# A change to a kernel

A Trainium2 kernel in Tile. Each change is traced through the code before it is run; then its result is given, and at the end why.

## The reference

~~~python
import math
import jax, jax.numpy as jnp
from jax import lax
import numpy as np
D_MODEL = 1024
BATCH = 1
SEQ = 512
DEPTH = 2
GRID_W = 64
ROPE_THETA = 10000.0
Q_BLOCK = 128
CHUNK = 128
LN_EPS = 1e-5
A_HEADS = 4
A_QK_DIM = 32
A_V_DIM = 64
A_WIDTH = A_HEADS * A_V_DIM
B_HEADS = 8
B_KV_HEADS = 2
B_HEAD_DIM = 64
B_GROUP = B_HEADS // B_KV_HEADS
B_WIDTH = B_HEADS * B_HEAD_DIM
C_GROUPS = 4
C_GROUP_DIM = 64
C_WIDTH = C_GROUPS * C_GROUP_DIM
MIX_WIDTH = A_WIDTH + B_WIDTH + C_WIDTH
A_QK_COLS = A_HEADS * 2 * A_QK_DIM
B_KV_COLS = B_KV_HEADS * B_HEAD_DIM
IN_SPLITS = (A_QK_COLS, A_QK_COLS, A_WIDTH, B_WIDTH, B_KV_COLS, B_KV_COLS, C_WIDTH, C_WIDTH)
IN_COLS = sum(IN_SPLITS)
IN_OFFSETS = tuple(int(o) for o in np.cumsum(IN_SPLITS)[:-1])
FFN_HIDDEN = -(-8 * D_MODEL // (3 * 256)) * 256
DEEPNORM_ALPHA = (2 * DEPTH) ** 0.25
DEEPNORM_BETA = (8 * DEPTH) ** -0.25
kernel_name = 'hymba_style_diffattn_gqa_axial_gmlp_deepnorm_encoder'
def layer_norm(x, g, b):
    xf = x.astype(jnp.float32)
    mu = jnp.mean(xf, axis=-1, keepdims=True)
    var = jnp.mean(jnp.square(xf - mu), axis=-1, keepdims=True)
    return ((xf - mu) * lax.rsqrt(var + LN_EPS) * g.astype(jnp.float32) + b.astype(jnp.float32)).astype(x.dtype)
def rms_norm(x, g):
    xf = x.astype(jnp.float32)
    ms = jnp.mean(jnp.square(xf), axis=-1, keepdims=True)
    return (xf * lax.rsqrt(ms + LN_EPS) * g.astype(jnp.float32)).astype(x.dtype)
def rope_cos_sin(pos, dim):
    inv = 1.0 / (ROPE_THETA ** (jnp.arange(0, dim, 2, dtype=jnp.float32) / dim))
    ang = pos.astype(jnp.float32)[:, None] * inv[None, :]
    ang = jnp.concatenate([ang, ang], axis=-1)
    return jnp.cos(ang), jnp.sin(ang)
def rotate_half(x):
    x1, x2 = jnp.split(x, 2, axis=-1)
    return jnp.concatenate([-x2, x1], axis=-1)
def apply_rope(x, cos, sin):
    shape = (cos.shape[0],) + (1,) * (x.ndim - 3) + (cos.shape[1],)
    cos = cos.reshape(shape)
    sin = sin.reshape(shape)
    return (x * cos + rotate_half(x) * sin).astype(x.dtype)
def apply_axial_rope(x, cos_r, sin_r, cos_c, sin_c):
    x_row, x_col = jnp.split(x, 2, axis=-1)
    return jnp.concatenate([apply_rope(x_row, cos_r, sin_r), apply_rope(x_col, cos_c, sin_c)], axis=-1)
def sweep_query_blocks(fn, q):
    bsz, s = q.shape[:2]
    nb = s // Q_BLOCK
    qb = jnp.moveaxis(q.reshape((bsz, nb, Q_BLOCK) + q.shape[2:]), 1, 0)
    out = lax.map(fn, qb)
    out = jnp.moveaxis(out, 0, 1)
    return out.reshape((bsz, s) + out.shape[3:])
def diff_attention(q, k, v, lam):
    scale = A_QK_DIM ** -0.5
    def block(qb):
        s = jnp.einsum('bqhcd,bkhcd->bhcqk', qb, k).astype(jnp.float32) * scale
        p = jax.nn.softmax(s, axis=-1)
        w = (p[:, :, 0] - lam * p[:, :, 1]).astype(v.dtype)
        return jnp.einsum('bhqk,bkhd->bqhd', w, v)
    return sweep_query_blocks(block, q)
def gqa_attention(q, k, v):
    scale = B_HEAD_DIM ** -0.5
    def block(qb):
        s = jnp.einsum('bqhgd,bkhd->bhgqk', qb, k).astype(jnp.float32) * scale
        p = jax.nn.softmax(s, axis=-1).astype(v.dtype)
        return jnp.einsum('bhgqk,bkhd->bqhgd', p, v)
    return sweep_query_blocks(block, q)
def chunked_spatial_gating(u, v, w_s, b_s, g, beta):
    bsz, s, _ = v.shape
    v = layer_norm(v, g, beta)
    vc = v.reshape(bsz, s // CHUNK, CHUNK, C_GROUPS, C_GROUP_DIM)
    mixed = jnp.einsum('gpq,bnqgd->bnpgd', w_s, vc) + b_s.T[None, None, :, :, None]
    return u * mixed.reshape(bsz, s, C_WIDTH)
def setup_inputs(seed: int = 0) -> dict:
    key = jax.random.key(seed)
    ks = jax.random.split(key, 20)
    nrm = jax.random.normal
    f32 = jnp.float32
    def gain(k, shape):
        return 1.0 + 0.02 * nrm(k, shape, f32)
    def bias(k, shape):
        return 0.02 * nrm(k, shape, f32)
    return {
        'x': nrm(ks[0], (BATCH, SEQ, D_MODEL), f32),
        'w_in': nrm(ks[1], (DEPTH, D_MODEL, IN_COLS), f32) * D_MODEL ** -0.5,
        'w_out': nrm(ks[2], (DEPTH, MIX_WIDTH, D_MODEL), f32) * (MIX_WIDTH ** -0.5 * DEEPNORM_BETA),
        'lam_qk': 0.1 * nrm(ks[3], (DEPTH, 4, A_QK_DIM), f32),
        'a_subln_g': gain(ks[4], (DEPTH, A_V_DIM)),
        'b_q_norm_g': gain(ks[5], (DEPTH, B_HEAD_DIM)),
        'b_k_norm_g': gain(ks[6], (DEPTH, B_HEAD_DIM)),
        'c_ln_g': gain(ks[7], (DEPTH, C_WIDTH)),
        'c_ln_b': bias(ks[8], (DEPTH, C_WIDTH)),
        'c_w_s': nrm(ks[9], (DEPTH, C_GROUPS, CHUNK, CHUNK), f32) * CHUNK ** -0.5,
        'c_b_s': gain(ks[10], (DEPTH, C_GROUPS, CHUNK)),
        'ln1_g': gain(ks[11], (DEPTH, D_MODEL)),
        'ln1_b': bias(ks[12], (DEPTH, D_MODEL)),
        'w_gate': nrm(ks[13], (DEPTH, D_MODEL, FFN_HIDDEN), f32) * D_MODEL ** -0.5,
        'w_up': nrm(ks[14], (DEPTH, D_MODEL, FFN_HIDDEN), f32) * D_MODEL ** -0.5,
        'w_down': nrm(ks[15], (DEPTH, FFN_HIDDEN, D_MODEL), f32) * (FFN_HIDDEN ** -0.5 * DEEPNORM_BETA),
        'ln2_g': gain(ks[16], (DEPTH, D_MODEL)),
        'ln2_b': bias(ks[17], (DEPTH, D_MODEL)),
    }
def reference(x, w_in, w_out, lam_qk, a_subln_g, b_q_norm_g, b_k_norm_g, c_ln_g, c_ln_b,
              c_w_s, c_b_s, ln1_g, ln1_b, w_gate, w_up, w_down, ln2_g, ln2_b):
    bsz, s, _ = x.shape
    rows = s // GRID_W
    t = jnp.arange(s, dtype=jnp.int32)
    row_id = jnp.repeat(jnp.arange(rows, dtype=jnp.int32), GRID_W)
    col_id = jnp.tile(jnp.arange(GRID_W, dtype=jnp.int32), rows)
    cos_a, sin_a = rope_cos_sin(t, A_QK_DIM)
    cos_r, sin_r = rope_cos_sin(row_id, B_HEAD_DIM // 2)
    cos_c, sin_c = rope_cos_sin(col_id, B_HEAD_DIM // 2)
    for l in range(DEPTH):
        lam_init = 0.8 - 0.6 * math.exp(-0.3 * l)
        h = jnp.einsum('bsd,de->bse', x, w_in[l])
        a_q, a_k, a_v, b_q, b_k, b_v, c_u, c_v = jnp.split(h, IN_OFFSETS, axis=-1)
        a_q = apply_rope(a_q.reshape(bsz, s, A_HEADS, 2, A_QK_DIM), cos_a, sin_a)
        a_k = apply_rope(a_k.reshape(bsz, s, A_HEADS, 2, A_QK_DIM), cos_a, sin_a)
        a_v = a_v.reshape(bsz, s, A_HEADS, A_V_DIM)
        lq = lam_qk[l].astype(jnp.float32)
        lam = jnp.exp(jnp.sum(lq[0] * lq[1])) - jnp.exp(jnp.sum(lq[2] * lq[3])) + lam_init
        a_o = diff_attention(a_q, a_k, a_v, lam)
        a_o = (rms_norm(a_o, a_subln_g[l]) * (1.0 - lam_init)).reshape(bsz, s, A_WIDTH)
        b_q = rms_norm(b_q.reshape(bsz, s, B_KV_HEADS, B_GROUP, B_HEAD_DIM), b_q_norm_g[l])
        b_q = apply_axial_rope(b_q, cos_r, sin_r, cos_c, sin_c)
        b_k = rms_norm(b_k.reshape(bsz, s, B_KV_HEADS, B_HEAD_DIM), b_k_norm_g[l])
        b_k = apply_axial_rope(b_k, cos_r, sin_r, cos_c, sin_c)
        b_v = b_v.reshape(bsz, s, B_KV_HEADS, B_HEAD_DIM)
        b_o = gqa_attention(b_q, b_k, b_v).reshape(bsz, s, B_WIDTH)
        c_o = chunked_spatial_gating(jax.nn.gelu(c_u), jax.nn.gelu(c_v),
                                     c_w_s[l], c_b_s[l], c_ln_g[l], c_ln_b[l])
        mix = jnp.einsum('bse,ed->bsd', jnp.concatenate([a_o, b_o, c_o], axis=-1), w_out[l])
        x = layer_norm(DEEPNORM_ALPHA * x + mix, ln1_g[l], ln1_b[l])
        hid = jax.nn.silu(jnp.einsum('bsd,df->bsf', x, w_gate[l])) * jnp.einsum('bsd,df->bsf', x, w_up[l])
        ffn = jnp.einsum('bsf,fd->bsd', hid, w_down[l])
        x = layer_norm(DEEPNORM_ALPHA * x + ffn, ln2_g[l], ln2_b[l])
    return x
_drawn_inputs = setup_inputs
def setup_inputs(seed=0):
    import zlib
    import numpy as np
    out = dict(_drawn_inputs(seed))
    spreads = {}
    factors = {'lam_qk': 4.083,
     'a_subln_g': 8.0,
     'b_q_norm_g': 8.0,
     'b_k_norm_g': 8.0,
     'c_ln_g': 8.0,
     'c_ln_b': 8.0,
     'c_b_s': 8.0}
    for name, (base, spread) in spreads.items():
        noise = np.random.default_rng([zlib.crc32(name.encode()), seed]).standard_normal(out[name].shape)
        drawn = base * np.exp(spread * noise) if base else spread * noise
        out[name] = __import__('jax').numpy.asarray(drawn.astype(out[name].dtype))
    for name, factor in factors.items():
        out[name] = (out[name] * factor).astype(out[name].dtype)
    return out
~~~

## The kernel

This version passes the check below.

~~~python
import math
import os
import numpy as np
import concourse.bacc as bacc
import concourse.bass as bass
import concourse.tile as tile
from concourse import mybir
from concourse.bass_utils import run_bass_kernel_spmd
from concourse.masks import make_identity
F32 = mybir.dt.float32
F32R = mybir.dt.float32r
AF = mybir.ActivationFunctionType
ALU = mybir.AluOpType
AX = mybir.AxisListType
PSUM = bass.MemoryType.PSUM
SPLIT = False
P = 128
D = 1024
T = 512
NT = T // P
DEPTH = 2
FFN = 2816
NF = FFN // P
KD = D // P
EPS = 1e-5
ALPHA = (2 * DEPTH) ** 0.25
NTAIL = 4
def r(ap):
    return ap.bitcast(F32R)
class Trunk:
    def __init__(self, nc, tc, dram, pool, psum):
        self.nc, self.tc, self.d = nc, tc, dram
        sb = lambda name, n: pool.tile([P, n], F32, name=name)
        self.X = sb("X", NT * D).rearrange("p (t d) -> p t d", t=NT)
        ns = 2 if SPLIT else 1
        self.XT = sb("XT", ns * KD * T)
        self.GB = sb("GB", 2 * D)
        self.HT = sb("HT", 22 * 1024)
        self.nring = 12
        self.RING = sb("RING", self.nring * 1024)
        self.SG = sb("SG", 2 * T)
        self.ident = sb("ident", P)
        self.tabs = sb("tabs", 4 * NT * 64)
        self.st = sb("st", 768)
        self.banks = [psum.tile([P, T], F32, name=f"bank{i}") for i in range(8)]
        make_identity(nc, self.ident)
        st = self.st
        self.mhalf = st[:, 0:32]
        nc.vector.memset(self.mhalf, -0.5)
        tab = self.tabs.rearrange("p (a t d) -> p a t d", a=4, t=NT)
        self.cosA, self.sinA, self.cosB, self.sinB = (tab[:, i] for i in range(4))
        kt = lambda t, i: t[:, i * KD * T:(i + 1) * KD * T].rearrange("p (k t) -> p k t", k=KD)
        self.xT = [kt(self.XT, i) for i in range(ns)]
        self.mixT = [kt(self.HT, i) for i in range(ns)]
        base = 8 * 1024
        ht = lambda off, n: self.HT[:, base + off:base + off + n]
        self.qkA = ht(0, 2048).rearrange("p (a t) -> p a t", a=4)
        self.qTB = ht(2048, 2048).rearrange("p (a t) -> p a t", a=4)
        self.kTB = ht(4096, 512)
        self.V = ht(4608, 1536).rearrange("p (t d) -> p t d", t=NT)
        self.W = [ht(6144 + 2048 * i, 2048).rearrange("p (k q) -> p k q", k=NT) for i in range(2)]
        self.uv = ht(6144, 2048).rearrange("p (t d) -> p t d", t=NT)
        self.vn = ht(8192, 1024).rearrange("p (t d) -> p t d", t=NT)
        self.co = ht(9216, 1024).rearrange("p (t d) -> p t d", t=NT)
        self.E = ht(10240, 4096)
        lo = KD * T if SPLIT else 0
        if SPLIT:
            self.t1 = [self.HT[:, 2048 + 512 * i:2048 + 512 * (i + 1)] for i in range(2)]
            self.t2 = [self.HT[:, 3072 + 512 * i:3072 + 512 * (i + 1)] for i in range(2)]
            self.sq = [self.HT[:, 6144 + 512 * i:6144 + 512 * (i + 1)] for i in range(2)]
        else:
            self.t1 = [self.HT[:, 4096 + 512 * i:4096 + 512 * (i + 1)] for i in range(2)]
            self.t2 = [self.HT[:, 5120 + 512 * i:5120 + 512 * (i + 1)] for i in range(2)]
            self.sq = [self.HT[:, 6144 + 512 * i:6144 + 512 * (i + 1)] for i in range(2)]
        self.queue = []
        self.issued = 0
        self.ring = [self.RING[:, i * 1024:(i + 1) * 1024] for i in range(self.nring)]
    def mm(self, out, lhs, rhs, start, stop):
        nc = self.nc
        if not SPLIT:
            nc.tensor.matmul(out, lhs[0], rhs[0], start=start, stop=stop)
            return
        lh, ll = r(lhs[0]), r(lhs[1])
        rh, rl = r(rhs[0]), r(rhs[1])
        nc.tensor.matmul(out, lh, rh, start=start, stop=False)
        nc.tensor.matmul(out, lh, rl, start=False, stop=False)
        nc.tensor.matmul(out, ll, rh, start=False, stop=stop)
    def put(self, dst, src):
        nc = self.nc
        if not SPLIT:
            nc.scalar.copy(out=dst[0], in_=src)
            return
        nc.scalar.copy(out=r(dst[0]), in_=src)
        nc.vector.tensor_tensor(out=r(dst[1]), in0=src, in1=dst[0], op=ALU.subtract)
    def load(self, src, slots):
        nc = self.nc
        if not SPLIT:
            nc.sync.dma_start(out=slots[0], in_=src)
            return [slots[0]]
        hi, lo = slots
        nc.sync.dma_start(out=lo, in_=src)
        nc.scalar.copy(out=r(hi), in_=lo)
        nc.vector.tensor_tensor(out=r(lo), in0=lo, in1=hi, op=ALU.subtract)
        return [hi, lo]
def build(nc, tc, d, ctx_pools):
    pool, psum = ctx_pools
    k = Trunk(nc, tc, d, pool, psum)
    NS = 2 if SPLIT else 1
    X, xT, mixT, B, st, ident = k.X, k.xT, k.mixT, k.banks, k.st, k.ident
    ACT, DVE, POOL, PE, SYNC = nc.scalar, nc.vector, nc.gpsimd, nc.tensor, nc.sync
    stp = [32]
    def small(n):
        if stp[0] + n > st.shape[1]:
            stp[0] = 32
        a = st[:, stp[0]:stp[0] + n]
        stp[0] += n
        return a
    def rsqrt(out, src, n):
        POOL.tensor_tensor(out=out, in0=src, in1=k.mhalf[:, 0:n], op=ALU.pow)
    order = []
    for l in range(DEPTH):
        for p in range(4):
            for i in range(4):
                order.append(("in", l, p, i))
        for i in (0, 1, 2, 3, 4, 5, 6, 7):
            order.append(("out", l, i))
        for j in range(NF):
            order.append(("gu", l, j, 0))
            order.append(("gu", l, j, 1))
        for j in range(NF):
            order.append(("dn", l, j))
    src = {}
    for key in order:
        if key[0] == "in":
            src[key] = d["w_in"][key[1], key[2], key[3]]
        elif key[0] == "out":
            src[key] = d["w_out"][key[1], key[2]]
        elif key[0] == "gu":
            src[key] = d["w_gu"][key[1], key[2], key[3]]
        else:
            src[key] = d["w_dn"][key[1], key[2]]
    free = list(range(k.nring))
    held = {}
    nxt = [0]
    def prefetch():
        while nxt[0] < len(order) and len(free) >= NS:
            key = order[nxt[0]]
            nxt[0] += 1
            s = [free.pop(0) for _ in range(NS)]
            held[key] = (k.load(src[key], [k.ring[i] for i in s]), s)
    def need(key):
        if key not in held:
            prefetch()
        return held[key][0]
    def done(key):
        free.extend(held.pop(key)[1])
        prefetch()
    def layer_norm_into(tb, src_fn, first, g, b):
        pass
    def residual(tb, banks, scale):
        for n in range(2):
            xs = X[:, tb, n * T:(n + 1) * T]
            if scale is None:
                DVE.tensor_tensor(out=xs, in0=xs, in1=banks[n], op=ALU.add)
            else:
                DVE.scalar_tensor_tensor(out=xs, in0=xs, scalar=scale, in1=banks[n], op0=ALU.mult, op1=ALU.add)
    def layer_norm(tb):
        bs = small(12).rearrange("p (a c) -> p a c", a=2)
        for n in range(2):
            DVE.bn_stats(out=bs[:, n], in_=X[:, tb, n * T:(n + 1) * T])
        mv = small(2)
        DVE.bn_aggr(out=mv, in_=bs)
        ve = small(1)
        DVE.tensor_scalar_add(out=ve, in0=mv[:, 1:2], scalar1=EPS)
        rs = small(1)
        rsqrt(rs, ve, 1)
        xs = X[:, tb]
        DVE.scalar_tensor_tensor(out=xs, in0=xs, scalar=mv[:, 0:1], in1=k.GB[:, 0:D], op0=ALU.subtract, op1=ALU.mult)
        DVE.scalar_tensor_tensor(out=xs, in0=xs, scalar=rs, in1=k.GB[:, D:2 * D], op0=ALU.mult, op1=ALU.add)
    def transpose_x(tb, banks):
        for hf in range(2):
            for c in range(4):
                kk = hf * 4 + c
                PE.transpose(banks[hf][:, c * P:(c + 1) * P], X[:, tb, kk * P:(kk + 1) * P], ident)
            k.put([x[:, hf * 4:hf * 4 + 4, tb * P:(tb + 1) * P] for x in xT],
                  banks[hf].rearrange("p (c t) -> p c t", c=4))
    def load_gb(l, which):
        SYNC.dma_start(out=k.GB[:, 0:D], in_=d[f"ln{which}_g"][l:l + 1, :].broadcast_to([P, D]))
        SYNC.dma_start(out=k.GB[:, D:2 * D], in_=d[f"ln{which}_b"][l:l + 1, :].broadcast_to([P, D]))
    for c in range(KD):
        if SPLIT:
            SYNC.dma_start(out=xT[1][:, c], in_=d["xT"][c])
        else:
            SYNC.dma_start(out=xT[0][:, c], in_=d["xT"][c])
        if SPLIT:
            ACT.copy(out=r(xT[0][:, c]), in_=xT[1][:, c])
            DVE.tensor_tensor(out=r(xT[1][:, c]), in0=xT[1][:, c], in1=xT[0][:, c], op=ALU.subtract)
        if c % 2 == 1:
            i = c // 2
            key = ("in", 0, 0, i)
            s = [free.pop(0) for _ in range(NS)]
            held[key] = (k.load(src[key], [k.ring[q] for q in s]), s)
            nxt[0] += 1
    SYNC.dma_start(out=k.tabs, in_=d["tabs"])
    prefetch()
    for tb in range(NT):
        SYNC.dma_start(out=X[:, tb], in_=d["x"][tb * P:(tb + 1) * P, :])
    for l in range(DEPTH):
        lam_init = 0.8 - 0.6 * math.exp(-0.3 * l)
        G = k.GB
        wsT = G[:, 0:512].rearrange("p (g q) -> p g q", g=4)
        clg, clb = G[:, 512:768], G[:, 768:1024]
        gq, gk, gsub = G[:, 1024:1088], G[:, 1088:1152], G[:, 1152:1216]
        lamq = G[:, 1216:1344]
        bs_ = G[:, 1344:1348]
        rt = G[:, 1408:1408 + 128].rearrange("p (a d) -> p a d", a=2)
        SYNC.dma_start(out=wsT, in_=d["c_w_sT"][l])
        SYNC.dma_start(out=clg, in_=d["c_ln_g"][l:l + 1, :].broadcast_to([P, 256]))
        SYNC.dma_start(out=clb, in_=d["c_ln_b"][l:l + 1, :].broadcast_to([P, 256]))
        SYNC.dma_start(out=gq, in_=d["b_q_norm_g"][l:l + 1, :].broadcast_to([P, 64]))
        SYNC.dma_start(out=gk, in_=d["b_k_norm_g"][l:l + 1, :].broadcast_to([P, 64]))
        SYNC.dma_start(out=gsub, in_=d["a_subln_g"][l:l + 1, :].broadcast_to([P, 64]))
        SYNC.dma_start(out=lamq, in_=d["lam_qk"][l:l + 1, :].broadcast_to([P, 128]))
        SYNC.dma_start(out=bs_, in_=d["c_b_sT"][l])
        def in_proj(p, banks, outer_tb, evac):
            keys = [("in", l, p, i) for i in range(4)]
            def w(kk):
                return [a[:, (kk % 2) * T:(kk % 2 + 1) * T] for a in need(keys[kk // 2])]
            def x_(kk, tb):
                return [a[:, kk, tb * P:(tb + 1) * P] for a in xT]
            if outer_tb:
                for tb in range(NT):
                    bk = B[banks[tb % len(banks)]]
                    for kk in range(KD):
                        k.mm(bk, x_(kk, tb), w(kk), kk == 0, kk == KD - 1)
                        if tb == NT - 1 and kk % 2 == 1:
                            done(keys[kk // 2])
                    evac(tb, bk)
            else:
                for kk in range(KD):
                    for tb in range(NT):
                        k.mm(B[banks[tb]], x_(kk, tb), w(kk), kk == 0, kk == KD - 1)
                    if kk % 2 == 1:
                        done(keys[kk // 2])
                for tb in range(NT):
                    evac(tb, B[banks[tb]])
        def evac_c(tb, bk):
            uv = k.uv[:, tb]
            ACT.activation(out=uv, in_=bk, func=AF.Gelu_apprx_tanh)
            v = uv[:, 256:512]
            bs = small(6)
            DVE.bn_stats(out=bs, in_=v)
            mv = small(2)
            DVE.bn_aggr(out=mv, in_=bs)
            ve = small(1)
            DVE.tensor_scalar_add(out=ve, in0=mv[:, 1:2], scalar1=EPS)
            rs = small(1)
            rsqrt(rs, ve, 1)
            DVE.scalar_tensor_tensor(out=v, in0=v, scalar=mv[:, 0:1], in1=clg, op0=ALU.subtract, op1=ALU.mult)
            DVE.scalar_tensor_tensor(out=k.vn[:, tb], in0=v, scalar=rs, in1=clb, op0=ALU.mult, op1=ALU.add)
        in_proj(0, [0, 1, 2, 5], l > 0, evac_c)
        pr = small(64)
        lq4 = lamq.rearrange("p (a b c) -> p a b c", a=2, b=2)
        DVE.tensor_tensor(out=pr.rearrange("p (a c) -> p a c", a=2), in0=lq4[:, :, 0], in1=lq4[:, :, 1], op=ALU.mult)
        sm = small(2)
        DVE.tensor_reduce(out=sm, in_=pr.rearrange("p (a c) -> p a c", a=2), op=ALU.add, axis=AX.X)
        def evac_a(tb, bk):
            t1, t2 = k.t1[tb % 2], k.t2[tb % 2]
            v4 = lambda t: t.rearrange("p (a m c) -> p a m c", a=2, m=8)
            v5 = lambda t: t.rearrange("p (a m h c) -> p a m h c", a=2, m=8, h=2)
            ca = k.cosA[:, tb].rearrange("p (a c) -> p a c", a=2).unsqueeze(2).broadcast_to([P, 2, 8, 32])
            sa = k.sinA[:, tb].rearrange("p (a h c) -> p a h c", a=2, h=2)
            DVE.tensor_tensor(out=v4(t1), in0=v4(bk), in1=ca, op=ALU.mult)
            for h in range(2):
                s_ = sa[:, :, h].unsqueeze(2).broadcast_to([P, 2, 8, 16])
                DVE.tensor_tensor(out=v5(t2)[:, :, :, h], in0=v5(bk)[:, :, :, 1 - h], in1=s_, op=ALU.mult)
            POOL.tensor_tensor(out=t1, in0=t1, in1=t2, op=ALU.add)
            tbk = B[3 + tb % 2]
            for c in range(4):
                PE.transpose(tbk[:, c * P:(c + 1) * P], t1[:, c * P:(c + 1) * P], ident)
            ACT.copy(out=k.qkA[:, :, tb * P:(tb + 1) * P], in_=tbk.rearrange("p (c t) -> p c t", c=4))
        in_proj(1, [6, 7, 0, 1], True, evac_a)
        for g2 in range(2):
            mb = B[5 + g2 * 2] if g2 == 0 else B[2]
            for gg in range(2):
                g = g2 * 2 + gg
                PE.matmul(mb[:, gg * 256:(gg + 1) * 256].rearrange("p (n d) -> p n d", n=NT),
                          wsT[:, g], k.vn[:, :, g * 64:(g + 1) * 64], start=True, stop=True)
                DVE.scalar_tensor_tensor(
                    out=k.co[:, :, g * 64:(g + 1) * 64],
                    in0=mb[:, gg * 256:(gg + 1) * 256].rearrange("p (n d) -> p n d", n=NT),
                    scalar=bs_[:, g:g + 1], in1=k.uv[:, :, g * 64:(g + 1) * 64], op0=ALU.add, op1=ALU.mult)
            tbk = B[3 + g2]
            for tb in range(NT):
                PE.transpose(tbk[:, tb * P:(tb + 1) * P], k.co[:, tb, g2 * P:(g2 + 1) * P], ident)
            k.put([m[:, 2 + g2] for m in mixT], tbk)
        gt = G[:, 1536:2048].rearrange("p (t d) -> p t d", t=NT)
        def rope_b(tb, src, nh, t1, t2, sq, cosg, sing):
            n = nh * 64
            t1, t2, sq = t1[:, 0:n], t2[:, 0:n], sq[:, 0:n]
            hd = lambda t: t.rearrange("p (h d) -> p h d", h=nh)
            ax = lambda t: t.rearrange("p (h a e c) -> p h a e c", h=nh, a=2, e=2)
            ACT.activation(out=sq, in_=src, func=AF.Square)
            ms = small(nh)
            DVE.tensor_reduce(out=ms, in_=hd(sq), op=ALU.add, axis=AX.X)
            me = small(nh)
            DVE.tensor_scalar(out=me, in0=ms, scalar1=1.0 / 64, scalar2=EPS, op0=ALU.mult, op1=ALU.add)
            rs = small(nh)
            rsqrt(rs, me, nh)
            DVE.tensor_tensor(out=hd(t1), in0=hd(src), in1=cosg.unsqueeze(1).broadcast_to([P, nh, 64]), op=ALU.mult)
            sg = sing.rearrange("p (a e c) -> p a e c", a=2, e=2)
            for e in range(2):
                DVE.tensor_tensor(out=ax(t2)[:, :, :, e], in0=ax(src)[:, :, :, 1 - e],
                                  in1=sg[:, :, e].unsqueeze(1).broadcast_to([P, nh, 2, 16]), op=ALU.mult)
            POOL.tensor_tensor(out=t1, in0=t1, in1=t2, op=ALU.add)
            DVE.tensor_tensor(out=hd(t1), in0=hd(t1), in1=rs.unsqueeze(2).broadcast_to([P, nh, 64]), op=ALU.mult)
            return t1
        def tables(g, scale):
            rg = rt[:, 0]
            gv = g.rearrange("p (a e c) -> p a e c", a=2, e=2)
            rv = rg.rearrange("p (a e c) -> p a e c", a=2, e=2)
            for e in range(2):
                POOL.tensor_copy(out=rv[:, :, e], in_=gv[:, :, 1 - e])
            return g, rg
        def gain_tabs(g, scale, dst_c, dst_s):
            gv = g.rearrange("p (a e c) -> p a e c", a=2, e=2)
            rg = rt[:, 0]
            rv = rg.rearrange("p (a e c) -> p a e c", a=2, e=2)
            for e in range(2):
                POOL.tensor_scalar_mul(out=rv[:, :, e], in0=gv[:, :, 1 - e], scalar1=scale)
            gs = rt[:, 1]
            POOL.tensor_scalar_mul(out=gs, in0=g, scalar1=scale)
            POOL.tensor_tensor(out=dst_c, in0=k.cosB, in1=gs.unsqueeze(1).broadcast_to([P, NT, 64]), op=ALU.mult)
            POOL.tensor_tensor(out=dst_s, in0=k.sinB, in1=rg.unsqueeze(1).broadcast_to([P, NT, 64]), op=ALU.mult)
        tq = [G[:, 1536 + 256 * i:1536 + 256 * (i + 1)].rearrange("p (t d) -> p t d", t=NT) for i in range(2)]
        tk = [k.SG[:, 256 * i:256 * (i + 1)].rearrange("p (t d) -> p t d", t=NT) for i in range(2)]
        gain_tabs(gk, 1.0, tk[0], tk[1])
        gain_tabs(gq, 64 ** -0.5, tq[0], tq[1])
        ktb = [None]
        def evac_b(tb, bk):
            ACT.copy(out=k.V[:, tb], in_=bk[:, 0:384])
            t = rope_b(tb, bk[:, 384:512], 2, k.t1[tb % 2], k.t2[tb % 2], k.sq[tb % 2], tk[0][:, tb], tk[1][:, tb])
            tbk = B[3 + tb % 2]
            PE.transpose(tbk[:, 0:P], t, ident)
            ACT.copy(out=k.kTB[:, tb * P:(tb + 1) * P], in_=tbk[:, 0:P])
        in_proj(2, [5, 6, 7, 2], True, evac_b)
        le = small(2)
        ACT.activation(out=le, in_=sm, func=AF.Exp)
        nl = small(1)
        DVE.scalar_tensor_tensor(out=nl, in0=le[:, 1:2], scalar=-lam_init, in1=le[:, 0:1], op0=ALU.add, op1=ALU.subtract)
        gs1 = small(64)
        DVE.tensor_scalar_mul(out=gs1, in0=gsub, scalar1=1.0 - lam_init)
        nlk = k.st[:, 0:1]
        Sb = [5, 6, 7]
        sbi = [0]
        def sbank():
            b = B[Sb[sbi[0] % 3]]
            sbi[0] += 1
            return b
        tbi = [0]
        def tbank():
            b = B[3 + tbi[0] % 2]
            tbi[0] += 1
            return b
        E = k.E
        ebuf = [[E[:, (3 * i + j) * T:(3 * i + j + 1) * T] for j in range(3)] for i in range(2)]
        oT = E[:, 3072:3584]
        on = E[:, 3584:4096].rearrange("p (t h d) -> p t h d", t=NT, h=2)
        ei = 0
        for h in range(4):
            wT = k.W[h % 2]
            s0s = small(4)
            for qb in range(NT):
                e = ebuf[ei % 2]
                ei += 1
                ss = [s0s[:, qb:qb + 1], small(1)]
                for m in range(2):
                    mp = 2 * h + m
                    rows = slice(32 * (mp % 4), 32 * (mp % 4) + 32)
                    S = sbank()
                    PE.matmul(S, k.qkA[rows, mp // 4, qb * P:(qb + 1) * P], k.qkA[rows, 2 + mp // 4, :],
                              start=True, stop=True, tile_position=(32 * (mp % 4), 0))
                    nm = small(1)
                    DVE.tensor_reduce(out=nm, in_=S, op=ALU.max, axis=AX.X, negate=True)
                    ACT.activation(out=e[m], in_=S, func=AF.Exp, bias=nm, accum_out=ss[m])
                r1 = small(1)
                DVE.reciprocal(out=r1, in_=ss[1])
                c = small(1)
                DVE.scalar_tensor_tensor(out=c, in0=ss[0], scalar=nl, in1=r1, op0=ALU.mult, op1=ALU.mult)
                DVE.scalar_tensor_tensor(out=e[2], in0=e[1], scalar=c, in1=e[0], op0=ALU.mult, op1=ALU.add)
                tbk = tbank()
                for kb in range(NT):
                    PE.transpose(tbk[:, kb * P:(kb + 1) * P], e[2][:, kb * P:(kb + 1) * P], ident)
                ACT.copy(out=wT[:, :, qb * P:(qb + 1) * P], in_=tbk.rearrange("p (k q) -> p k q", k=NT))
            r0 = small(4)
            DVE.reciprocal(out=r0, in_=s0s)
            pv = B[2]
            for kb in range(NT):
                PE.matmul(pv[0:64, :], k.V[:, kb, h * 64:(h + 1) * 64], wT[:, kb], start=kb == 0, stop=kb == NT - 1)
            ACT.copy(out=oT[0:64, :], in_=pv[0:64, :])
            tbk = tbank()
            for tb in range(NT):
                PE.transpose(tbk[:, tb * 64:(tb + 1) * 64], oT[0:64, tb * P:(tb + 1) * P], ident[0:64, 0:64])
            DVE.tensor_tensor(out=on[:, :, h % 2], in0=tbk[:, 0:256].rearrange("p (t d) -> p t d", t=NT),
                              in1=r0.unsqueeze(2).broadcast_to([P, NT, 64]), op=ALU.mult)
            if h % 2 == 1:
                onf = E[:, 3584:4096]
                o3 = onf.rearrange("p (a d) -> p a d", a=8)
                sq = oT
                ACT.activation(out=sq, in_=onf, func=AF.Square)
                ms = small(8)
                DVE.tensor_reduce(out=ms, in_=sq.rearrange("p (a d) -> p a d", a=8), op=ALU.add, axis=AX.X)
                me = small(8)
                DVE.tensor_scalar(out=me, in0=ms, scalar1=1.0 / 64, scalar2=EPS, op0=ALU.mult, op1=ALU.add)
                rs = small(8)
                rsqrt(rs, me, 8)
                DVE.tensor_tensor(out=o3, in0=o3, in1=rs.unsqueeze(2).broadcast_to([P, 8, 64]), op=ALU.mult)
                DVE.tensor_tensor(out=o3, in0=o3, in1=gs1.unsqueeze(1).broadcast_to([P, 8, 64]), op=ALU.mult)
                tbk = tbank()
                for tb in range(NT):
                    PE.transpose(tbk[:, tb * P:(tb + 1) * P], onf[:, tb * P:(tb + 1) * P], ident)
                k.put([m[:, h // 2] for m in mixT], tbk)
        def evac_q(tb, bk):
            t = rope_b(tb, bk, 8, k.t1[tb % 2], k.t2[tb % 2], k.sq[tb % 2], tq[0][:, tb], tq[1][:, tb])
            tbk = tbank()
            for c in range(4):
                PE.transpose(tbk[:, c * P:(c + 1) * P], t[:, c * P:(c + 1) * P], ident)
            ACT.copy(out=k.qTB[:, :, tb * P:(tb + 1) * P], in_=tbk.rearrange("p (c t) -> p c t", c=4))
        in_proj(3, [0, 1], True, evac_q)
        load_gb(l, 1)
        def attn_b(qb):
            pv = B[2]
            for j in range(2):
                wT = k.W[j].rearrange("p k (c q) -> p k c q", c=4)
                rows = slice(64 * j, 64 * j + 64)
                for c in range(4):
                    S = sbank()
                    PE.matmul(S, k.qTB[rows, c, qb * P:(qb + 1) * P], k.kTB[rows, :], start=True, stop=True,
                              tile_position=(64 * j, 0))
                    nm = small(1)
                    DVE.tensor_reduce(out=nm, in_=S, op=ALU.max, axis=AX.X, negate=True)
                    p_ = E[:, (4 * j + c) * T:(4 * j + c + 1) * T]
                    s_ = small(1)
                    ACT.activation(out=p_, in_=S, func=AF.Exp, bias=nm, accum_out=s_)
                    rs = small(1)
                    DVE.reciprocal(out=rs, in_=s_)
                    DVE.tensor_scalar_mul(out=p_, in0=p_, scalar1=rs)
                    tbk = tbank()
                    for kb in range(NT):
                        PE.transpose(tbk[:, kb * P:(kb + 1) * P], p_[:, kb * P:(kb + 1) * P], ident)
                    ACT.copy(out=wT[:, :, c], in_=tbk.rearrange("p (k q) -> p k q", k=NT))
                for kb in range(NT):
                    PE.matmul(pv[rows, :], k.V[:, kb, 256 + j * 64:256 + (j + 1) * 64], k.W[j][:, kb],
                              start=kb == 0, stop=kb == NT - 1)
            k.put([m[:, 4:8, qb * P:(qb + 1) * P] for m in mixT], pv.rearrange("p (c q) -> p c q", c=4))
        def w_out(tb, ks, scale, last):
            for n in range(2):
                for kk in ks:
                    w = need(("out", l, kk))
                    k.mm(B[n], [m[:, kk, tb * P:(tb + 1) * P] for m in mixT], [a[:, n * T:(n + 1) * T] for a in w],
                         kk == ks[0], kk == ks[-1])
            residual(tb, [B[0], B[1]], scale)
            if last:
                for kk in ks:
                    done(("out", l, kk))
        AC, BB = (0, 1, 2, 3), (4, 5, 6, 7)
        def finish1(tb):
            w_out(tb, BB, None, tb == NT - 1)
            layer_norm(tb)
            transpose_x(tb, [B[3], B[4]])
        attn_b(0)
        w_out(0, AC, ALPHA, False)
        attn_b(1)
        w_out(1, AC, ALPHA, False)
        finish1(0)
        attn_b(2)
        w_out(2, AC, ALPHA, False)
        finish1(1)
        attn_b(3)
        w_out(3, AC, ALPHA, True)
        finish1(2)
        finish1(3)
        load_gb(l, 2)
        hw = NS * T
        hT = [k.HT[:, j * hw:(j + 1) * hw] for j in range(NF)]
        pairs = [(0, 1), (5, 6), (2, 7), (3, 4)]
        def gate_up(j, bk, toks):
            for a in range(2):
                w = need(("gu", l, j, a))
                for kk in range(KD):
                    k.mm(B[bk[a]][:, toks], [q[:, kk * P:(kk + 1) * P] for q in w], [x[:, kk, toks] for x in xT],
                         kk == 0, kk == KD - 1)
        def hidden(j, bk):
            sg = k.SG[:, (j % 2) * T:(j % 2 + 1) * T]
            ACT.activation(out=sg, in_=B[bk[0]], func=AF.Silu)
            if SPLIT:
                DVE.tensor_tensor(out=sg, in0=sg, in1=B[bk[1]], op=ALU.mult)
                ACT.copy(out=r(hT[j][:, 0:T]), in_=sg)
                DVE.tensor_tensor(out=r(hT[j][:, T:2 * T]), in0=sg, in1=hT[j][:, 0:T], op=ALU.subtract)
            else:
                DVE.tensor_tensor(out=hT[j], in0=sg, in1=B[bk[1]], op=ALU.mult)
        early = slice(0, 3 * P)
        late = slice(3 * P, T)
        for j in range(2):
            gate_up(j, pairs[j % 4], early)
        for j in range(2):
            gate_up(j, pairs[j % 4], late)
            done(("gu", l, j, 0))
            done(("gu", l, j, 1))
            hidden(j, pairs[j % 4])
        for j in range(2, NF):
            gate_up(j, pairs[j % 4], slice(0, T))
            done(("gu", l, j, 0))
            done(("gu", l, j, 1))
            hidden(j, pairs[j % 4])
        dbank = [[2, 7], [3, 4], [0, 1], [5, 6]]
        first = [pairs[(NF - 4) % 4], pairs[(NF - 3) % 4], pairs[(NF - 2) % 4], pairs[(NF - 1) % 4]]
        dbank = [list(p) for p in first]
        def down(j, tb, n):
            w = need(("dn", l, j))
            hp = [hT[j][:, i * T + tb * P:i * T + (tb + 1) * P] for i in range(NS)]
            k.mm(B[dbank[tb][n]], hp, [a[:, n * T:(n + 1) * T] for a in w], j == 0, j == NF - 1)
        for j in range(NF - NTAIL):
            for tb in range(NT):
                for n in range(2):
                    down(j, tb, n)
            done(("dn", l, j))
        for tb in range(NT):
            for n in range(2):
                for j in range(NF - NTAIL, NF):
                    down(j, tb, n)
            if tb == NT - 1:
                for j in range(NF - NTAIL, NF):
                    done(("dn", l, j))
            bk = [B[dbank[tb][0]], B[dbank[tb][1]]]
            residual(tb, bk, ALPHA)
            layer_norm(tb)
            if l == DEPTH - 1:
                SYNC.dma_start(out=d["out"][tb * P:(tb + 1) * P, :], in_=X[:, tb])
            else:
                transpose_x(tb, bk)
def rope_tables():
    def cs(pos, dim):
        inv = (1.0 / (np.float32(10000.0) ** (np.arange(0, dim, 2, dtype=np.float32) / np.float32(dim)))).astype(np.float32)
        ang = pos.astype(np.float32)[:, None] * inv[None, :]
        ang = np.concatenate([ang, ang], axis=-1)
        sgn = np.concatenate([-np.ones(dim // 2, np.float32), np.ones(dim // 2, np.float32)])
        return np.cos(ang).astype(np.float32), (np.sin(ang) * sgn).astype(np.float32)
    t = np.arange(T)
    ca, sa = cs(t, 32)
    cr, sr = cs(t // 64, 32)
    cc, sc = cs(t % 64, 32)
    s = np.float32(32 ** -0.5)
    tabs = [np.concatenate([ca * s, ca], 1), np.concatenate([sa * s, sa], 1),
            np.concatenate([cr, cc], 1), np.concatenate([sr, sc], 1)]
    a = np.stack(tabs).reshape(4, NT, P, 64)
    return np.ascontiguousarray(a.transpose(2, 0, 1, 3).reshape(P, 4 * NT * 64).astype(np.float32))
def lay_out(i):
    c = np.ascontiguousarray
    x = np.asarray(i["x"])[0]
    L = DEPTH
    w = np.asarray(i["w_in"])
    bq = w[:, :, 768:1280].reshape(L, D, 2, 4, 64).transpose(0, 1, 3, 2, 4).reshape(L, D, 512)
    panels = [w[:, :, 1536:2048], w[:, :, 0:512],
              np.concatenate([w[:, :, 512:768], w[:, :, 1408:1536], w[:, :, 1280:1408]], 2), bq]
    w_in = np.stack(panels, 1).reshape(L, 4, 4, 2, P, T).transpose(0, 1, 2, 4, 3, 5).reshape(L, 4, 4, P, 1024)
    wo = np.asarray(i["w_out"])
    wb = wo[:, 256:768].reshape(L, 2, 4, 64, D).transpose(0, 2, 1, 3, 4).reshape(L, 512, D)
    w_out = np.concatenate([wo[:, 0:256], wo[:, 768:1024], wb], 1).reshape(L, KD, P, D)
    gu = np.stack([np.asarray(i["w_gate"]), np.asarray(i["w_up"])], 1)
    w_gu = gu.reshape(L, 2, KD, P, NF, P).transpose(0, 4, 1, 3, 2, 5).reshape(L, NF, 2, P, 1024)
    w_dn = np.asarray(i["w_down"]).reshape(L, NF, P, D)
    f = lambda n: np.asarray(i[n])
    return {
        "x": c(x), "xT": c(x.T.reshape(KD, P, T)), "w_in": c(w_in), "w_out": c(w_out), "w_gu": c(w_gu), "w_dn": c(w_dn),
        "tabs": rope_tables(), "lam_qk": c(f("lam_qk").reshape(L, 128)), "a_subln_g": c(f("a_subln_g")),
        "b_q_norm_g": c(f("b_q_norm_g")), "b_k_norm_g": c(f("b_k_norm_g")), "c_ln_g": c(f("c_ln_g")),
        "c_ln_b": c(f("c_ln_b")), "c_w_sT": c(f("c_w_s").transpose(0, 3, 1, 2)), "c_b_sT": c(f("c_b_s").transpose(0, 2, 1)),
        "ln1_g": c(f("ln1_g")), "ln1_b": c(f("ln1_b")), "ln2_g": c(f("ln2_g")), "ln2_b": c(f("ln2_b")),
    }
def kernel(**inputs):
    arrays = lay_out(inputs)
    nc = bacc.Bacc("TRN2", target_bir_lowering=False, num_devices=1)
    d = {n: nc.dram_tensor(n, a.shape, mybir.dt.from_np(a.dtype), kind="ExternalInput").ap() for n, a in arrays.items()}
    d["out"] = nc.dram_tensor("out", (T, D), F32, kind="ExternalOutput").ap()
    with tile.TileContext(nc) as tc:
        with tc.tile_pool(name="sb", bufs=1) as pool, tc.tile_pool(name="ps", bufs=1, space=PSUM) as psum:
            build(nc, tc, d, (pool, psum))
    res = run_bass_kernel_spmd(nc, [arrays], core_ids=[0])
    return res.results[0]["out"].reshape(1, T, D)
~~~

## The check

Each version is built for the chip and then run in the instruction-level simulator with its race detector on. The run must end, and the outputs must be finite and agree with the reference within bounds. A version can fail by a data race, a semaphore race, a deadlock, NaN or inf, wrong values, a read of memory that it has not written, or a refusal by the build. The simulator fills memory that was never written with NaN and refuses most reads of bytes that still belong to an earlier tile. Tile gives a tile its slot at its first write; tiles of one tag take their slots in the order in which the code first writes them, while other ready work may be reordered; a deadlock over slots is found when the kernel is built.

## Change 1, to the kernel above

~~~diff
--- before.py
+++ after.py
@@ -13,7 +13,7 @@
 ALU = mybir.AluOpType
 AX = mybir.AxisListType
 PSUM = bass.MemoryType.PSUM
-SPLIT = False
+SPLIT = True
 P = 128
 D = 1024
 T = 512
@@ -24,20 +24,25 @@
 KD = D // P
 EPS = 1e-5
 ALPHA = (2 * DEPTH) ** 0.25
-NTAIL = 4
+NTAIL = 3
 def r(ap):
     return ap.bitcast(F32R)
 class Trunk:
     def __init__(self, nc, tc, dram, pool, psum):
-        self.nc, self.tc, self.d = nc, tc, dram
+        self.nc, self.tc, self.d, self.pool = nc, tc, dram, pool
         sb = lambda name, n: pool.tile([P, n], F32, name=name)
         self.X = sb("X", NT * D).rearrange("p (t d) -> p t d", t=NT)
-        ns = 2 if SPLIT else 1
+        self.ns = ns = 2 if SPLIT else 1
         self.XT = sb("XT", ns * KD * T)
         self.GB = sb("GB", 2 * D)
-        self.HT = sb("HT", 22 * 1024)
-        self.nring = 12
-        self.RING = sb("RING", self.nring * 1024)
+        self.nring = 10 if SPLIT else 14
+        RING = sb("RING", self.nring * 1024)
+        self.ring = [RING[:, i * 1024:(i + 1) * 1024] for i in range(self.nring)]
+        if SPLIT:
+            self.nraw = 3
+            RAW = sb("RAW", self.nraw * 1024)
+            self.raw = [RAW[:, i * 1024:(i + 1) * 1024] for i in range(self.nraw)]
+            self.rawi = 0
         self.SG = sb("SG", 2 * T)
         self.ident = sb("ident", P)
         self.tabs = sb("tabs", 4 * NT * 64)
@@ -49,11 +54,18 @@
         nc.vector.memset(self.mhalf, -0.5)
         tab = self.tabs.rearrange("p (a t d) -> p a t d", a=4, t=NT)
         self.cosA, self.sinA, self.cosB, self.sinB = (tab[:, i] for i in range(4))
-        kt = lambda t, i: t[:, i * KD * T:(i + 1) * KD * T].rearrange("p (k t) -> p k t", k=KD)
-        self.xT = [kt(self.XT, i) for i in range(ns)]
-        self.mixT = [kt(self.HT, i) for i in range(ns)]
-        base = 8 * 1024
-        ht = lambda off, n: self.HT[:, base + off:base + off + n]
+        self.xT = [self.XT[:, i * KD * T:(i + 1) * KD * T].rearrange("p (k t) -> p k t", k=KD) for i in range(ns)]
+    def region(self, tag, name, n):
+        return self.pool.tile([P, n], F32, tag=tag, name=name)
+    def start_layer(self, l):
+        ns = self.ns
+        parts = lambda t: [t[:, i * 4 * T:(i + 1) * 4 * T].rearrange("p (k t) -> p k t", k=4) for i in range(ns)]
+        self.parts = parts
+        self.mixAC = parts(self.region("r0", f"mixAC{l}", 4096))
+        rope = self.region("r1", f"rope{l}", 4096)
+        self.t1, self.t2, self.sq = ([rope[:, 512 * (2 * a + i):512 * (2 * a + i + 1)] for i in range(2)] for a in range(3))
+        att = self.region("r2", f"att{l}", 14336)
+        ht = lambda off, n: att[:, off:off + n]
         self.qkA = ht(0, 2048).rearrange("p (a t) -> p a t", a=4)
         self.qTB = ht(2048, 2048).rearrange("p (a t) -> p a t", a=4)
         self.kTB = ht(4096, 512)
@@ -63,18 +75,18 @@
         self.vn = ht(8192, 1024).rearrange("p (t d) -> p t d", t=NT)
         self.co = ht(9216, 1024).rearrange("p (t d) -> p t d", t=NT)
         self.E = ht(10240, 4096)
-        lo = KD * T if SPLIT else 0
-        if SPLIT:
-            self.t1 = [self.HT[:, 2048 + 512 * i:2048 + 512 * (i + 1)] for i in range(2)]
-            self.t2 = [self.HT[:, 3072 + 512 * i:3072 + 512 * (i + 1)] for i in range(2)]
-            self.sq = [self.HT[:, 6144 + 512 * i:6144 + 512 * (i + 1)] for i in range(2)]
-        else:
-            self.t1 = [self.HT[:, 4096 + 512 * i:4096 + 512 * (i + 1)] for i in range(2)]
-            self.t2 = [self.HT[:, 5120 + 512 * i:5120 + 512 * (i + 1)] for i in range(2)]
-            self.sq = [self.HT[:, 6144 + 512 * i:6144 + 512 * (i + 1)] for i in range(2)]
-        self.queue = []
-        self.issued = 0
-        self.ring = [self.RING[:, i * 1024:(i + 1) * 1024] for i in range(self.nring)]
+    def start_mix_b(self, l):
+        self.mixB = self.parts(self.region("r1", f"mixB{l}", 4096))
+    def start_ffn(self, l):
+        w = self.ns * T
+        self.hT = []
+        for tag, n in (("r0", 4096), ("r1", 4096), ("r2", 14336)):
+            t = self.region(tag, f"hT{tag}{l}", n)
+            for i in range(n // w):
+                if len(self.hT) < NF:
+                    self.hT.append(t[:, i * w:(i + 1) * w])
+    def mix(self, kk):
+        return [m[:, kk % 4] for m in (self.mixAC if kk < 4 else self.mixB)]
     def mm(self, out, lhs, rhs, start, stop):
         nc = self.nc
         if not SPLIT:
@@ -98,15 +110,17 @@
             nc.sync.dma_start(out=slots[0], in_=src)
             return [slots[0]]
         hi, lo = slots
-        nc.sync.dma_start(out=lo, in_=src)
-        nc.scalar.copy(out=r(hi), in_=lo)
-        nc.vector.tensor_tensor(out=r(lo), in0=lo, in1=hi, op=ALU.subtract)
+        raw = self.raw[self.rawi % self.nraw]
+        self.rawi += 1
+        nc.sync.dma_start(out=raw, in_=src)
+        nc.scalar.copy(out=r(hi), in_=raw)
+        nc.vector.tensor_tensor(out=r(lo), in0=raw, in1=hi, op=ALU.subtract)
         return [hi, lo]
 def build(nc, tc, d, ctx_pools):
     pool, psum = ctx_pools
     k = Trunk(nc, tc, d, pool, psum)
     NS = 2 if SPLIT else 1
-    X, xT, mixT, B, st, ident = k.X, k.xT, k.mixT, k.banks, k.st, k.ident
+    X, xT, B, st, ident = k.X, k.xT, k.banks, k.st, k.ident
     ACT, DVE, POOL, PE, SYNC = nc.scalar, nc.vector, nc.gpsimd, nc.tensor, nc.sync
     stp = [32]
     def small(n):
@@ -122,7 +136,7 @@
         for p in range(4):
             for i in range(4):
                 order.append(("in", l, p, i))
-        for i in (0, 1, 2, 3, 4, 5, 6, 7):
+        for i in (4, 5, 6, 7):
             order.append(("out", l, i))
         for j in range(NF):
             order.append(("gu", l, j, 0))
@@ -130,7 +144,7 @@
         for j in range(NF):
             order.append(("dn", l, j))
     src = {}
-    for key in order:
+    for key in order + [("out", l, i) for l in range(DEPTH) for i in range(4)]:
         if key[0] == "in":
             src[key] = d["w_in"][key[1], key[2], key[3]]
         elif key[0] == "out":
@@ -155,8 +169,10 @@
     def done(key):
         free.extend(held.pop(key)[1])
         prefetch()
-    def layer_norm_into(tb, src_fn, first, g, b):
-        pass
+    def load_out_ac(l):
+        xs = [k.XT[:, i * 1024:(i + 1) * 1024] for i in range(4 * NS)]
+        for i in range(4):
+            held[("out", l, i)] = (k.load(src[("out", l, i)], xs[NS * i:NS * i + NS]), [])
     def residual(tb, banks, scale):
         for n in range(2):
             xs = X[:, tb, n * T:(n + 1) * T]
@@ -187,14 +203,15 @@
     def load_gb(l, which):
         SYNC.dma_start(out=k.GB[:, 0:D], in_=d[f"ln{which}_g"][l:l + 1, :].broadcast_to([P, D]))
         SYNC.dma_start(out=k.GB[:, D:2 * D], in_=d[f"ln{which}_b"][l:l + 1, :].broadcast_to([P, D]))
+    k.start_layer(0)
     for c in range(KD):
         if SPLIT:
-            SYNC.dma_start(out=xT[1][:, c], in_=d["xT"][c])
+            raw = k.E[:, c * T:(c + 1) * T]
+            SYNC.dma_start(out=raw, in_=d["xT"][c])
+            ACT.copy(out=r(xT[0][:, c]), in_=raw)
+            DVE.tensor_tensor(out=r(xT[1][:, c]), in0=raw, in1=xT[0][:, c], op=ALU.subtract)
         else:
             SYNC.dma_start(out=xT[0][:, c], in_=d["xT"][c])
-        if SPLIT:
-            ACT.copy(out=r(xT[0][:, c]), in_=xT[1][:, c])
-            DVE.tensor_tensor(out=r(xT[1][:, c]), in0=xT[1][:, c], in1=xT[0][:, c], op=ALU.subtract)
         if c % 2 == 1:
             i = c // 2
             key = ("in", 0, 0, i)
@@ -206,6 +223,8 @@
     for tb in range(NT):
         SYNC.dma_start(out=X[:, tb], in_=d["x"][tb * P:(tb + 1) * P, :])
     for l in range(DEPTH):
+        if l > 0:
+            k.start_layer(l)
         lam_init = 0.8 - 0.6 * math.exp(-0.3 * l)
         G = k.GB
         wsT = G[:, 0:512].rearrange("p (g q) -> p g q", g=4)
@@ -293,8 +312,7 @@
             tbk = B[3 + g2]
             for tb in range(NT):
                 PE.transpose(tbk[:, tb * P:(tb + 1) * P], k.co[:, tb, g2 * P:(g2 + 1) * P], ident)
-            k.put([m[:, 2 + g2] for m in mixT], tbk)
-        gt = G[:, 1536:2048].rearrange("p (t d) -> p t d", t=NT)
+            k.put(k.mix(2 + g2), tbk)
         def rope_b(tb, src, nh, t1, t2, sq, cosg, sing):
             n = nh * 64
             t1, t2, sq = t1[:, 0:n], t2[:, 0:n], sq[:, 0:n]
@@ -315,13 +333,6 @@
             POOL.tensor_tensor(out=t1, in0=t1, in1=t2, op=ALU.add)
             DVE.tensor_tensor(out=hd(t1), in0=hd(t1), in1=rs.unsqueeze(2).broadcast_to([P, nh, 64]), op=ALU.mult)
             return t1
-        def tables(g, scale):
-            rg = rt[:, 0]
-            gv = g.rearrange("p (a e c) -> p a e c", a=2, e=2)
-            rv = rg.rearrange("p (a e c) -> p a e c", a=2, e=2)
-            for e in range(2):
-                POOL.tensor_copy(out=rv[:, :, e], in_=gv[:, :, 1 - e])
-            return g, rg
         def gain_tabs(g, scale, dst_c, dst_s):
             gv = g.rearrange("p (a e c) -> p a e c", a=2, e=2)
             rg = rt[:, 0]
@@ -419,7 +430,7 @@
                 tbk = tbank()
                 for tb in range(NT):
                     PE.transpose(tbk[:, tb * P:(tb + 1) * P], onf[:, tb * P:(tb + 1) * P], ident)
-                k.put([m[:, h // 2] for m in mixT], tbk)
+                k.put(k.mix(h // 2), tbk)
         def evac_q(tb, bk):
             t = rope_b(tb, bk, 8, k.t1[tb % 2], k.t2[tb % 2], k.sq[tb % 2], tq[0][:, tb], tq[1][:, tb])
             tbk = tbank()
@@ -427,6 +438,8 @@
                 PE.transpose(tbk[:, c * P:(c + 1) * P], t[:, c * P:(c + 1) * P], ident)
             ACT.copy(out=k.qTB[:, :, tb * P:(tb + 1) * P], in_=tbk.rearrange("p (c t) -> p c t", c=4))
         in_proj(3, [0, 1], True, evac_q)
+        load_out_ac(l)
+        k.start_mix_b(l)
         load_gb(l, 1)
         def attn_b(qb):
             pv = B[2]
@@ -452,12 +465,12 @@
                 for kb in range(NT):
                     PE.matmul(pv[rows, :], k.V[:, kb, 256 + j * 64:256 + (j + 1) * 64], k.W[j][:, kb],
                               start=kb == 0, stop=kb == NT - 1)
-            k.put([m[:, 4:8, qb * P:(qb + 1) * P] for m in mixT], pv.rearrange("p (c q) -> p c q", c=4))
+            k.put([m[:, :, qb * P:(qb + 1) * P] for m in k.mixB], pv.rearrange("p (c q) -> p c q", c=4))
         def w_out(tb, ks, scale, last):
             for n in range(2):
                 for kk in ks:
                     w = need(("out", l, kk))
-                    k.mm(B[n], [m[:, kk, tb * P:(tb + 1) * P] for m in mixT], [a[:, n * T:(n + 1) * T] for a in w],
+                    k.mm(B[n], [m[:, tb * P:(tb + 1) * P] for m in k.mix(kk)], [a[:, n * T:(n + 1) * T] for a in w],
                          kk == ks[0], kk == ks[-1])
             residual(tb, [B[0], B[1]], scale)
             if last:
@@ -481,8 +494,8 @@
         finish1(2)
         finish1(3)
         load_gb(l, 2)
-        hw = NS * T
-        hT = [k.HT[:, j * hw:(j + 1) * hw] for j in range(NF)]
+        k.start_ffn(l)
+        hT = k.hT
         pairs = [(0, 1), (5, 6), (2, 7), (3, 4)]
         def gate_up(j, bk, toks):
             for a in range(2):
~~~

### Trace

**Step 1. The hunks in order.**
- `SPLIT = True`: every `mm` becomes three float32r matmuls, and every `put` and `load` writes a hi and a lo part. `NTAIL` goes from 4 to 3.
- `Trunk.__init__`: HT is removed, the ring has 10 slots, RAW has 3 slots, and XT doubles to 8192 columns.
- `region`, `start_layer`, `start_mix_b`, `start_ffn`: tags r0, r1 and r2 (4096, 4096 and 14336 columns), one slot each.
- `load`: the DMA lands in RAW, then ACT writes hi and DVE writes lo.
- `order`: out keys 0..3 are dropped. `load_out_ac` puts them into XT instead.
- The initial xT load is staged through `k.E`.
- `mix(kk)` replaces the mixT slices in `put`, `attn_b` and `w_out`.
- Dead helpers (`layer_norm_into`, `gt`, `tables`) go.
- `load_out_ac(l)` and `k.start_mix_b(l)` follow `in_proj(3, ...)`. `k.start_ffn(l)` follows `load_gb(l, 2)`.

**Step 2. Is there space?** Bytes per partition: X 16384, XT 32768, GB 8192, RING 40960, RAW 12288, SG 4096, ident 512, tabs 4096, st 3072, r0 16384, r1 16384, r2 57344. The sum is 212480. The Trainium skill's SBUF page gives about 208 KiB usable. That leaves a few hundred bytes. The printed tiles fit; anything the builder reserves besides them is not printed, so a small risk remains.

**Step 3. Are the float32r operands legal and rounded by their writers?** `mm` reads `r(lhs[0])`, `r(lhs[1])` and the same for rhs. The writers are `nc.scalar.copy(out=r(hi), in_=raw)` and `nc.vector.tensor_tensor(out=r(lo), ...)` for weights, the same pair in `put`, the same in the initial xT load, and `ACT.copy(out=r(hT[j][:, 0:T]), in_=sg)` with its DVE partner for hT. Each operand is written through the float32r view. DVE in `put` takes one PSUM input (`src`) and one SBUF input, so no instruction has two PSUM inputs. The accumulation flags are start on the first product only and stop on the third. Nothing illegal shows.

**Step 4. Do the ring counts suffice?** Ten slots at two per key hold five keys. `in_proj` with `outer_tb` needs four keys at once. The BB half of `w_out` needs 4..7, four keys. The early and late `gate_up` for j = 0, 1 holds four. The tail with `NTAIL = 3` holds three. At the start, four keys go out inside the c loop, and `prefetch()` adds the fifth. RAW is reused every third load, with its readers (ACT and DVE) traced before the next DMA. No key is demanded while the ring is full of other keys, since `order` matches the use order once out 0..3 are removed.

**Step 5. Can the tags deadlock or hand over early?**
- r0: mixAC0 is last read in `w_out(3, AC, ALPHA, True)`, before hT[0] is written by `hidden(0, ...)`.
- r1: rope0 is last used by `evac_q` in `in_proj(3)`. mixB0 is first written by the `put` in `attn_b(0)` and last read in `finish1(3)`. hT[4] follows.
- r2: att0 ends with `attn_b(3)`. hT[8] follows.
- With w = 1024, hT takes 4 + 4 + 14 = 22 tiles, equal to NF.

In layer 1, `start_layer(1)` follows all `down` reads. No tile is used after its successor's first write, so the cycle does not arise.

**Step 6. Are reads preceded by writes?** E starts at 10240 of att, and eight chunks of 512 fill its 4096 columns. `uv`, `vn`, `co` and W stay below 10240. The staged x in E is read by ACT and DVE before attention overwrites E. mixAC gets indexes 2 and 3 from the spatial gating and 0 and 1 from the A heads, both parts each, before any `w_out`. mixB columns for qb are written by `attn_b(qb)` before `finish1(qb)` reads them. The first-write rule holds here.

**Step 7. How long do the AC weights live in XT, and does something write XT meanwhile?** `load_out_ac` uses `xs = [k.XT[:, i * 1024:(i + 1) * 1024] for i in range(4 * NS)]`, eight pieces covering all 8192 columns. Key ("out", l, 0) has hi in 0..1023 and lo in 1024..2047. Key 3 ends at 8191. The load itself is sound: `in_proj(3)` has read xT by then, and the overlap orders the new writes behind those reads.

The call sequence is not touched by any hunk: `attn_b(0)`, `w_out(0, AC, ...)`, `attn_b(1)`, `w_out(1, AC, ...)`, `finish1(0)`, `attn_b(2)`, `w_out(2, AC, ...)`, `finish1(1)`, `attn_b(3)`, `w_out(3, AC, ...)`.

`finish1(0)` ends in `transpose_x(tb, [B[3], B[4]])`, whose `put` writes `x[:, hf * 4:hf * 4 + 4, tb * P:(tb + 1) * P] for x in xT`. `xT` is made of views on XT: part 0 is columns 0..4095, part 1 is 4096..8191. For tb = 0 it writes 0..127, 512..639, 1024..1151, 1536..1663 and so on through 7680..7807.

**Step 8. What does `w_out(2, AC, ...)` then read?** `need(("out", l, 0))` still returns the XT pieces, because `held` is popped only at `last`, in `w_out(3)`. For n = 0 the hi weight is XT 0..511, of which columns 0..127 are now transposed normalised x of tokens 0..127. The lo weight is 1024..1535, with 1024..1151 replaced by the hi part of x channels 256..383. For n = 1, columns 512..639 and 1536..1663 are replaced likewise. The same happens for keys 1, 2 and 3.

Before `w_out(3, AC, ...)`, `finish1(1)` also replaces columns 128..255 of each 512.

Could the order of execution save it? The accesses overlap in one tile, so Tile orders `w_out(2)`'s reads after the earlier traced writes of `finish1(0)`. The clobbered data is read on every schedule, without a race and without an unwritten byte.

**Step 9. How large is the error?** The weights are drawn at about 1024^-0.5 × 0.5, near 0.016. The replacing values are LayerNorm outputs, near 1. For tokens 256..383, 256 of 1024 output channels receive sums over 512 mix features against x instead of weights. For tokens 384..511 it is 512 channels. The mean and variance of `layer_norm` then spread the error over the whole row. Everything stays finite. The later FFN reads of xT are of freshly written transposes, so they carry this error onward, and layer 1 attention spreads it to all tokens.

**Step 10. Weighing.** The certain fault is the reuse of XT for the AC output weights while `transpose_x` for earlier token blocks already fills XT. It yields finite wrong values on every schedule. A build refusal over the few hundred spare bytes comes earlier if it comes, but no printed line makes it happen. The forecast is wrong values.

Verdict before the run: it gives wrong values (chance of passing: 3 in 100).

### Result

The version gave wrong values.

~~~text
output 0 (1, 512, 1024): relative error 1.076e+00 (under 2e-2 is asked for); farthest at (0, 379, 610): -7.016424179077148 for 2.2370941638946533
~~~

## Trying a fix

Steps 7 and 8 found it. Token 379 lies in block 2 and channel 610 in columns 512..639, which `finish1(0)` overwrites before `w_out(2, AC, ...)`; error 1.076 fits. Every AC product must precede the first `transpose_x`; mixAC is complete, so only the calls move.

~~~diff
--- before.py
+++ after.py
@@ -486,10 +486,10 @@
         attn_b(1)
         w_out(1, AC, ALPHA, False)
+        w_out(2, AC, ALPHA, False)
+        w_out(3, AC, ALPHA, True)
         finish1(0)
         attn_b(2)
-        w_out(2, AC, ALPHA, False)
         finish1(1)
         attn_b(3)
-        w_out(3, AC, ALPHA, True)
         finish1(2)
         finish1(3)
~~~

All AC reads of XT now precede the first transpose write, and Tile orders that write behind them. Each block still gets its scaled AC sum once, then its BB sum. Space and tags are unchanged; `done` on keys 0..3 frees no ring slot, and keys 4..7 stay held. The remaining risk is a second numeric fault in the split path that the large error hid, which the trace makes unlikely. Chance of passing: 93 in 100.

The patched version passed the check.

The run confirms the order repair: with all four AC products ahead of `finish1(0)`, the patched version passed in the simulator, but was not run on a chip. It cures the fault. It gives up the interleaving of the AC products of blocks 2 and 3 with later attention. The cause's "must precede" is too strong: it holds only while these weights stay in XT. Deferring the transposes of `finish1` behind the AC products would also serve.

## Why change 1 failed

The deciding rule comes from the code: `held` keeps views, not copies, so a later ordered write through `xT` replaces the weights. A chip following that order would compute the same wrong values (not run). Before the change the out weights sat in ring slots, and nothing read xT between `in_proj(3)` and `gate_up`, so early transposes were harmless.

The trace in hindsight. The forecast was right. Steps 7 and 8 decided it; their column ranges and step 9's channel counts of 256 and 512 recount correctly.

Step 9 is false in part: "The replacing values are LayerNorm outputs, near 1". Keys 0 and 1 lie in columns 0..4095 and receive hi parts. Keys 2 and 3 lie in 4096..8191 and receive the lo parts, small residuals. So only 256 of the 512 AC features meet values near 1; the other 256 meet nearly zero weights. Step 8's "The same happens for keys 1, 2 and 3" therefore holds for the columns, but for keys 2 and 3 not for the values. Step 1 is loose in one place: `attn_b` writes `k.mixB` directly and does not go through `mix(kk)`. The outcome is unaffected.

Step 2's total of 212480 recounts. Its doubt about builder reserves, repeated in step 10, is settled: the version was built and ran. The patched version, with the same tiles, also showed no second fault in the check.

To carry over. When a change parks long-lived data in a buffer thought idle, list every later write through any view of that buffer up to the last read of the data, including writes made for other token blocks in an interleaved loop.
